# A change to a kernel

A Trainium2 kernel in raw Bass. Each change is traced through the code before it is run; then its result is given, and at the end why.

## The inputs

From the reference program:

~~~python
D_MODEL = 1024
BATCH = 1
SEQ = 1024
DEPTH = 2
CTX_LEN = 256
GRID_W = 64
HEAD_DIM = 64
A_Q_HEADS = 8
A_KV_HEADS = 2
A_GROUP = A_Q_HEADS // A_KV_HEADS
WINDOW = 128
ATTN_BLOCK = 128
ROPE_BASE = 10000.0
GLA_HEADS = 4
GLA_DK = 64
GLA_DV = 128
GLA_RANK = 16
GLA_TAU = 16.0
GLA_CHUNK = 64
A_Q_W = A_Q_HEADS * HEAD_DIM
A_KV_W = A_KV_HEADS * HEAD_DIM
GLA_K_W = GLA_HEADS * GLA_DK
GLA_V_W = GLA_HEADS * GLA_DV
EVEN_SPLITS = (A_Q_W, A_KV_W, A_KV_W, GLA_K_W, GLA_K_W, GLA_V_W, GLA_V_W, 2 * GLA_RANK)
EVEN_IN = sum(EVEN_SPLITS)
MIX_W = A_Q_W + GLA_V_W
CONV_W = 3
N_GROUPS = 4
EXPERTS_PER_GROUP = 8
N_EXPERTS = N_GROUPS * EXPERTS_PER_GROUP
TOP_K = 2
D_EXPERT = 512
MOE_BLOCK = 128
N_EVEN = (DEPTH + 1) // 2
N_ODD = DEPTH // 2
DEEPNORM_ALPHA = (2.0 * DEPTH) ** 0.25
DEEPNORM_BETA = (8.0 * DEPTH) ** -0.25
LN_EPS = 1e-5
RMS_EPS = 1e-6
kernel_name = 'hybrid_dit_swa_gla_shortconv_hmoe'
_drawn_inputs = setup_inputs
def setup_inputs(seed: int = 0) -> dict:
    key = jax.random.key(seed)
    ks = jax.random.split(key, 25)
    D = D_MODEL
    def nrm(k, shape, s):
        return jax.random.normal(k, shape, jnp.float32) * s
    return {
        'x': nrm(ks[0], (BATCH, SEQ, D), 1.0),
        'c': nrm(ks[1], (BATCH, D), 1.0),
        'ctx': nrm(ks[2], (BATCH, CTX_LEN, D), 1.0),
        'c_ctx': nrm(ks[3], (D,), 1.0),
        'w_in_even': nrm(ks[4], (N_EVEN, D, EVEN_IN), D ** -0.5),
        'w_out_even': nrm(ks[5], (N_EVEN, MIX_W, D), MIX_W ** -0.5 * DEEPNORM_BETA),
        'attn_sink': nrm(ks[6], (N_EVEN, A_Q_HEADS), 1.0),
        'gla_wa2': nrm(ks[7], (N_EVEN, 2, GLA_RANK, GLA_K_W), GLA_RANK ** -0.5),
        'gla_ba': nrm(ks[8], (N_EVEN, 2, GLA_K_W), 0.1),
        'gla_norm_w': 1.0 + nrm(ks[9], (N_EVEN, GLA_V_W), 0.02),
        'w_in_odd': nrm(ks[10], (N_ODD, D, 3 * D), D ** -0.5),
        'conv_w': nrm(ks[11], (N_ODD, CONV_W, D), CONV_W ** -0.5),
        'conv_b': nrm(ks[12], (N_ODD, D), 0.02),
        'w_out_odd': nrm(ks[13], (N_ODD, D, D), D ** -0.5 * DEEPNORM_BETA),
        'ada_w': nrm(ks[14], (DEPTH, D, 6 * D), 0.5 * D ** -0.5),
        'ada_b': nrm(ks[15], (DEPTH, 6 * D), 0.02),
        'ln_w': 1.0 + nrm(ks[16], (DEPTH, 2, D), 0.02),
        'ln_b': nrm(ks[17], (DEPTH, 2, D), 0.02),
        'router_wg': nrm(ks[18], (DEPTH, D, N_GROUPS), D ** -0.5),
        'router_bg': nrm(ks[19], (DEPTH, N_GROUPS), 0.01),
        'router_we': nrm(ks[20], (DEPTH, D, N_EXPERTS), D ** -0.5),
        'router_be': nrm(ks[21], (DEPTH, N_EXPERTS), 0.01),
        'moe_w1': nrm(ks[22], (DEPTH, N_EXPERTS, D, D_EXPERT), D ** -0.5),
        'moe_w3': nrm(ks[23], (DEPTH, N_EXPERTS, D, D_EXPERT), D ** -0.5),
        'moe_w2': nrm(ks[24], (DEPTH, N_EXPERTS, D_EXPERT, D), D_EXPERT ** -0.5 * DEEPNORM_BETA),
    }
def setup_inputs(seed=0):
    import zlib
    import numpy as np
    out = dict(_drawn_inputs(seed))
    spreads = {}
    factors = {'ctx': 7.578,
     'c_ctx': 4.34,
     'attn_sink': 64.0,
     'gla_wa2': 6.463,
     'gla_ba': 8.0,
     'gla_norm_w': 64.0,
     'conv_b': 21.867,
     'ada_b': 3.816,
     'router_bg': 58.212,
     'router_be': 56.04}
    for name, (base, spread) in spreads.items():
        noise = np.random.default_rng([zlib.crc32(name.encode()), seed]).standard_normal(out[name].shape)
        drawn = base * np.exp(spread * noise) if base else spread * noise
        out[name] = __import__('jax').numpy.asarray(drawn.astype(out[name].dtype))
    for name, factor in factors.items():
        out[name] = (out[name] * factor).astype(out[name].dtype)
    return out
~~~

## The kernel

This version passes the check below. Parts that the changes do not touch are left out, as marked.

~~~python
from contextlib import ExitStack
import numpy as np
import concourse.bass as bass
from concourse import mybir
D, SEQ, CTX, DEPTH = 1024, 1024, 256, 2
P = 128
NT, NTC = SEQ // P, (SEQ + CTX) // P
KC = D // P
EVEN_IN = 2336
Q0, K0, V0, GQ0, GK0, GV0, R0, G0 = 0, 512, 640, 768, 1024, 1280, 1792, 2304
HEADS, HD = 8, 64
GH, DV = 4, 128
# ... lines 13 to 45 left out
        _, _, _slot, BEFORE[_n] = _held.pop(0)
# ... lines 47 to 60 left out
C_AT, _n = {}, 0
for _name, _w in C_LAYOUT:
    C_AT[_name] = (_n, _n + _w)
    _n += _w
C_W = _n
# ... lines 66 to 110 left out
def program(nc, T, out):
    f32, i32 = mybir.dt.float32, mybir.dt.int32
    ALU, ACT, AX = mybir.AluOpType, mybir.ActivationFunctionType, mybir.AxisListType
    MUL, ADD, SUB, MAX, MIN = ALU.mult, ALU.add, ALU.subtract, ALU.max, ALU.min
    ctx = ExitStack()
    with ctx:
        sems = {}
        def S(name):
            if name not in sems:
                sems[name] = ctx.enter_context(nc.semaphore(name))
            return sems[name]
        def sb(name, shape, dt=f32):
            return ctx.enter_context(nc.sbuf_tensor(name, shape, dt))
        def hold(eng):
            eng.sem_inc(S("held"), 1)
# ... lines 126 to 131 left out
            def wait(self):
                self.eng.wait_ge(self.sem, self.n)
        bigA = sb("bigA", [P, 24576])
        bigB = sb("bigB", [P, 10240])
        bigC = sb("bigC", [P, 8192])
        cst = sb("cst", [P, C_W])
        gate = sb("gate", [P, 2, D])
# ... lines 139 to 141 left out
        normw = sb("normw", [P, GH * DV])
        alpha_i = sb("alpha_i", [P, P])
        lowT = sb("lowT", [P, NTC * P])[:, :].rearrange("p (t i) -> p t i", t=NTC)
# ... lines 145 to 147 left out
        def bank(b, n=1):
            return banks[b // 2][:, (b % 2) * 512:(b % 2 + n) * 512]
# ... lines 150 to 153 left out
        def at(big, off, *shape):
            n = int(np.prod(shape))
            v = big[:, off:off + n]
            if len(shape) == 1:
                return v
            names = "abcd"[:len(shape)]
            return v.rearrange(f"p ({' '.join(names)}) -> p {' '.join(names)}", **dict(zip(names[1:], shape[1:])))
# ... lines 161 to 182 left out
        convp = col(32).rearrange("p (m c) -> p m c", m=4)
# ... lines 184 to 264 left out
        lane_is = [at(bigB, 1024, NT, P), at(bigB, 3072, NT, P)]
        step_is = at(bigB, 7392, 16, TABLE)
        first_key, first_is = bigB[:, 6200:6216], at(bigB, 3072, NT, P)
# ... lines 268 to 276 stand in the diff
            return 2 * q + (c if s == 0 else 1 - c)
        PAIRS, SLOTS_ALL = 4 * NT, 4 * NT + 4
        def pair_at(p):
            n, r = p // 4, p % 4
            keys = [(k, t) for k, t in enumerate((n - 1, n, NT, NT + 1, n + 1)) if 0 <= t < NT or 2 <= k < 4]
# ... lines 282 to 288 left out
        def run_over(eng, n_over, block_):
            with eng.Fori(0, OVER // OVER_TURN) as i:
# ... lines 291 to 310 left out
        def unit_of(g, t):
            return units.index((g, t))
# ... lines 313 to 319 left out
        def normed_mod(i):
            return lncol[:, i, 1], lncol[:, i, 0]
        def logits_at(t):
# ... lines 323 to 328 stand in the diff
        def _(sp):
            def load(dst, src, name, **how):
                sp.dma_start(dst, src, **how).then_inc(S(name), 16)
            def x_tile(t):
                if t >= 3:
                    sp.wait_ge(S("u_T"), t - 2)
                src = T["x"][0, t * P:(t + 1) * P, :] if t < NT else T["ctx"][0, (t - NT) * P:(t - NT + 1) * P, :]
                load(xring[t % 3], src, f"x_in{t % 3}")
            load(craw[:, 0, :], T["c"].rearrange("o (p k) -> (o p) k", k=KC), "cond_in")
            load(craw[:, 1, :], T["c_ctx"].rearrange("(p k) -> p k", k=KC), "cond_in")
            ada_k = [T["ada_w"][l].rearrange("(p k) n -> p k n", k=KC) for l in range(DEPTH)]
            for n in range(4):
                if n == 3:
                    x_tile(0)
                load(ada_first[:, 2 * n:2 * n + 2, :], ada_k[0][:, 2 * n:2 * n + 2, 0:2 * D], f"ada_in{n}")
                if n == 0:
                    load(cst[:, 0:C_FIRST], T["const_f"][:, 0:C_FIRST], "const_in")
# ... lines 346 to 410 left out
            def piece(l, n):
# ... lines 412 to 424 left out
                src = T[("moe_w1", "moe_w3", "moe_w2")[m]][l].rearrange("e (p h k) n -> p e h (k n)", p=P, h=2)[:, :, h]
                if q < 2:
                    src = src[:, q, :]
                else:
                    e = sp.value_load(order[0:1, q:q + 1], min_val=0, max_val=NE - 1)
                    src = src[:, bass.ds(e, 1), :].squeeze(1)
                slot = SLOT_OF[m, h, q][0]
                if slot >= 12:
                    dst = bigC[:, 2048 * (slot - 12):2048 * (slot - 11)]
                else:
                    b0, b1 = SLOT_BLOCKS[slot]
                    dst = bigA[:, D * b0:D * (b0 + 2)]
                    if b1 != b0 + 1:
                        dst, src = blocks[:, b0:b1 + 1:b1 - b0, :], src.rearrange("p (b n) -> p b n", b=2)
# ... lines 439 to 455 left out
            for l in range(DEPTH):
# ... lines 457 to 473 left out
                with sp.Fori(0, OVER // OVER_TURN) as i:
                    with sp.If(OVER_TURN * i < n_over):
                        sp.wait_ge(S(f"h_mm{l}"), 4 * NB)
                        sp.wait_ge(S(f"y_mm{l}"), NB)
                        for o in [OVER_TURN * i + j for j in range(OVER_TURN)]:
                            e = sp.value_load(ov[0:1, bass.ds(o, 1)], min_val=0, max_val=NE - 1)
                            for m, name in enumerate(("moe_w1", "moe_w3", "moe_w2")):
                                src = T[name][l].rearrange("e (p k) n -> p e (k n)", p=P)
# ... lines 482 to 485 left out
                                hold(sp)
                                load((w13_over[0], w13_over[1], w2_over)[m].rearrange("p k n -> p (k n)"), src[:, bass.ds(e, 1), :].squeeze(1), f"w_over{l}_{m}")
                            sp.wait_ge(S(f"y_over{l}"), 16 * (o + 1))
# ... lines 489 to 495 stand in the diff
                    rows = y_dram[l][t * 2 * P:(t + 1) * 2 * P, :].rearrange("(p k) n -> p k n", k=2)
                    if t == 0:
                        load(pair[:, 0, :, 0:512], rows[:, :, 0:512], "pair_in0")
                        load(pair[:, 0, :, 512:], rows[:, :, 512:], "x_in2")
                    else:
# ... lines 501 to 530 stand in the diff
        def _(pe):
            mm, tp = nc.tensor.matmul, nc.tensor.transpose
            def transposes(src, b, n=KC):
                for k in range(n):
                    last = tp(bank(b + k // 4)[:, (k % 4) * P:(k % 4 + 1) * P], cols(src, n)[:, k, :], ident)
                return last
            def fill(b, n):
                for _ in range(n):
                    mm(bank(b), cc("ones"), cst[:, 0:512], start=True, stop=True, skip_group_check=True)
            pe.wait_ge(S("cond_ok"), 1)
            for k in range(KC):
                if k % 2 == 0:
                    pe.wait_ge(S(f"ada_in{k // 2}"), 16)
                for n in range(4):
                    last = mm(bank(0)[32 * n:32 * n + 32, :], cond[:, k, :], ada_first[:, k, n * 512:(n + 1) * 512],
# ... lines 546 to 593 left out
            def side(t):
# ... lines 595 to 602 left out
                if t < NT:
                    pe.wait_ge(S("rope"), t + 1)
                    for r in range(4):
                        for g in range(2):
                            mm(bank(b)[HD * g:HD * g + HD, r * P:(r + 1) * P],
                               proj[:, t, (4 * g + r) * HD:(4 * g + r + 1) * HD], ident, start=True, stop=True,
                               skip_group_check=True)
# ... lines 610 to 640 left out
            def scores(p):
# ... lines 642 to 645 left out
                for c0, c1, t in parts:
# ... lines 647 to 649 left out
                    for g in range(2):
                        last = mm(banks[g][:, c0:c1], proj[HD * g:HD * g + HD, n, r * P:(r + 1) * P],
                                  kT[HD * g:HD * g + HD, t:t + (c1 - c0) // P, :], start=True, stop=True,
                                  skip_group_check=True)
# ... lines 654 to 669 left out
            def values(p):
# ... lines 671 to 675 left out
                for k, t in keys:
                    for g in range(2):
                        last = mm(bank(4)[HD * g:HD * g + HD, r * P:(r + 1) * P], proj[:, t, V0 + g * HD:V0 + (g + 1) * HD],
                                  prT[:, p % 2, g, k * P:(k + 1) * P], start=(k == keys[0][0]), stop=(k == keys[-1][0]),
                                  skip_group_check=True)
# ... lines 681 to 712 left out
            def gla_first(slot):
# ... lines 714 to 731 left out
                elif stage == 3:
                    pe.wait_ge(S("g_am"), 2 * m + 2)
                    for u in range(2):
                        for s in range(2):
                            for r in range(2):
                                h = 2 * r + u
                                mm(bank((5, 7)[u])[:, (2 * s + r) * DV:(2 * s + r + 1) * DV], amat[:, u, s, r, :],
                                   proj[:, ts[s], GV0 + h * DV:GV0 + (h + 1) * DV], start=(s == r == 0), stop=False,
                                   skip_group_check=True)
            def gla_second(slot):
# ... lines 742 to 761 left out
                else:
                    pe.wait_ge(S("g_st"), 4 + 2 * m + 1)
                    for s in range(2):
                        for r in range(2):
                            for c in range(2):
                                for u in range(2):
                                    rows = slice(HD * u, HD * u + HD)
                                    last = mm(bank((5, 7)[u])[64 * c:64 * c + 64, (2 * s + r) * DV:(2 * s + r + 1) * DV],
                                              exp_b[rows, s, r, 64 * c:64 * c + 64],
                                              states[rows, s, state_at(s, c, m % 2), r, :], start=False, stop=True,
                                              skip_group_check=True)
# ... lines 773 to 784 left out
            def rows_T(l, t):
                pe.wait_ge(S("nrm"), 2 * l * NT + t + 1)
                n = l * (2 * NT) + t
                if t:
                    pe.wait_ge(S("tile_a"), n)
                    pe.wait_ge(S("tile_d"), n)
                transposes(hh[:, t], 6).then_inc(S("tile_T"), 1)
            def logits(l, t):
# ... lines 793 to 795 left out
                dst = logits_at(t)
                mm(dst, cc("ones")[0:1, :], rbias[0:1, :], start=True, stop=False)
                pe.wait_ge(S("tile_a"), n + 1)
                pe.wait_ge(S("tile_d"), n + 1)
                for k in range(KC):
                    last = mm(dst, hT[l][t % 2][k], wr[:, k, :], start=False, stop=(k == KC - 1))
                if t in (SEL - 1, NT - 1):
# ... lines 803 to 827 stand in the diff
                for n in range(2):
                    odd_part(t, n, 0, KC).then_inc(S("out_mm"), 1)
                    if n == 0:
# ... lines 831 to 839 left out
            def mixed_product(t):
                def half(k0, lhs):
                    for n in range(2):
                        for k in range(4):
                            last = mm(bank(2 * (t % 2) + n), lhs[:, k, :], wout[k0 + k][:, n * 512:(n + 1) * 512],
                                      start=(k0 + k == 0), stop=(k0 + k == KC - 1), skip_group_check=True)
                        if k0:
                            last.then_inc(S("out_mm"), 1)
# ... lines 848 to 872 left out
            def moe(l):
# ... lines 874 to 880 left out
                mm(bank(3)[0:NE, NE:NE + 4], ahead[:, NT, :], cc("ones")[:, 0:4], start=True, stop=True,
                   skip_group_check=True).then_inc(S("route_mm"), 1)
# ... lines 883 to 892 left out
                mm(bank(5)[0:1, NE:2 * NE], cc("ones")[0:NE, 0:1], rows4[:, 3 * NE:], start=True, stop=True,
                   skip_group_check=True).then_inc(S("route_mm"), 1)
# ... lines 895 to 900 left out
                def gathered_T(b, j, loads, at_=2):
                    pe.wait_ge(S(f"xg_in{l}_{j}"), 16 * loads)
# ... lines 903 to 960 left out
                def block_of(i, j):
# ... lines 962 to 964 left out
                    for m in range(2):
                        pe.wait_ge(S(f"w_over{l}_{m}"), 16 * (b + 1 - NB))
                        for k in range(KC):
                            last = mm(bank(m), xT[:, j, k, :], w13_over[m][:, k, :], start=(k == 0), stop=(k == KC - 1))
# ... lines 969 to 974 left out
                    for n in range(2):
                        for k in range(DE // P):
                            last = mm(bank(6 + n), gT[:, k, :], w2_over[:, k, n * 512:(n + 1) * 512], start=(k == 0),
# ... lines 978 to 994 stand in the diff
                if t < 2:
                    pe.wait_ge(S(f"x_in{t}"), (128, 112)[t] + 16 * (l + 1))
                else:
                    pe.wait_ge(S(f"pair_in{t % 2}"), 112 * l + 16 + 32 * (t // 2))
                    pe.wait_ge(S("nrm"), NT * (2 * l + 1) + t - 1)
                for n in range(2):
                    mm(bank(sum_at(t) + n), alpha_i[:, :], hback[:, t % 2, n * 512:(n + 1) * 512], start=True, stop=False,
                       skip_group_check=True)
# ... lines 1003 to 1016 left out
            def stream_T(t):
# ... lines 1018 to 1021 left out
                else:
                    pe.wait_ge(S("tile_a"), n - 1)
                    pe.wait_ge(S("tile_d"), n - 1)
# ... lines 1025 to 1028 left out
            gate_rows(2, diag1[:, 0], 2)
            for t in range(NT):
                combined(0, t)
                if t == 0:
# ... lines 1033 to 1046 stand in the diff
            last_rows(1)
            moe(1)
            for t in range(2):
                residual_part(1, t)
# ... lines 1051 to 1053 left out
        def _(act):
            A = Steps(act, "act_step")
            go = nc.scalar.activation
            def modulated(dst, b, mod, done, k0=0, k1=4):
                shift, scale = mod
                for k in range(k0, k1):
                    last = go(dst[k], bank(b + k // 4)[:, (k % 4) * P:(k % 4 + 1) * P], ACT.Identity,
                              bias=shift[:, k:k + 1], scale=scale[:, k:k + 1])
                last.then_inc(S(done), 1)
            def gate_row(n, j, b):
                act.wait_ge(S("gate_rows"), n + 1)
                dst = gate[:, j, :].rearrange("p (q k) -> p k q", k=KC)
# ... lines 1066 to 1069 left out
            go(condx, craw, ACT.Exp, scale=-1.0).then_inc(S("cond_a"), 1)
            act.wait_ge(S("ada_mm"), 1)
            go(mrow, bank(0), ACT.Copy).then_inc(S("cond_a"), 1)
            act.wait_ge(S("cond_ok"), 2)
            def u_tile(t):
                act.wait_ge(S("u_T"), t + 1)
                dst, mod = parts(uT[:, :, t * P:(t + 1) * P]), mod_of(0, 0, int(t >= NT))
# ... lines 1077 to 1081 left out
            for n, (g, t) in enumerate(units):
                if by_act(n):
                    lo, w = unit_cols(g, t)
                    act.wait_ge(S("proj_mm"), n + 1)
                    go(proj[:, t, lo:lo + w], bank(n % 3)[:, 0:w], ACT.Copy).then_inc(S("proj_a"), 1)
# ... lines 1087 to 1091 left out
                if 0 <= n - side_from < NT:
                    t = n - side_from
                    act.wait_ge(S("side_T"), t + 1)
                    go(proj[:, t, 0:512], bank(4 + 2 * (t % 2)), ACT.Copy).then_inc(S("q_ev"), 1)
                if n == last_unit[3]:
                    for t in range(NT):
# ... lines 1098 to 1100 left out
                        go(r_gate, r_gate, ACT.Silu).then_inc(S("r_silu"), 1)
                if n in lots:
# ... lines 1103 to 1112 left out
                    for home in homes:
                        go(home, home, ACT.Ln, bias=1.0).then_inc(S("gate_ln"), 1)
# ... lines 1115 to 1121 left out
            def probs_out(p, g):
# ... lines 1123 to 1126 left out
                go(prT[:, p % 2, g, lo:384], bank(1)[:, P + lo:512], ACT.Copy).then_inc(S("pt_a"), 1)
            def decays(n, lat):
# ... lines 1129 to 1140 left out
                go(exp_rest[:, :, :].rearrange("p s k -> p (s k)"), bank(6), ACT.Exp).then_inc(S("g_rest"), 1)
            for slot in range(SLOTS_ALL):
# ... lines 1143 to 1148 left out
                if 3 <= slot < PAIRS + 3 and (slot - 3) % 4 == 3:
                    n = (slot - 3) // 4
                    act.wait_ge(S("pv_mm"), slot - 2)
                    go(proj[:, n, 0:512], bank(4), ACT.Copy).then_inc(S("o_ev"), 1)
# ... lines 1153 to 1166 left out
            go(rms, ms, ACT.Sqrt, bias=epsc[:, 1:2], scale=1.0 / DV).then_inc(S("rms_a"), 1)
            def ln(norm, t, src):
                j, n = t % 2, NT * norm + t
                act.wait_ge(S("var"), n + 1)
                go(sd[:, j:j + 1], mv[:, j, 1:2], ACT.Sqrt, bias=epsc[:, 0:1]).then_inc(S("sd"), 1)
                act.wait_ge(S("nmr"), n + 1)
                go(hh[:, t], src, ACT.Identity, bias=nm[:, j:j + 1], scale=rs[:, j:j + 1]).then_inc(S("nrm"), 1)
            def moe(l):
                act.wait_ge(S("route_d"), l + 1)
                go(g_exp, g_dif, ACT.Exp)
                go(ex, dlt, ACT.Exp).then_inc(S("route_a"), 1)
# ... lines 1178 to 1180 left out
                def silu(b):
                    act.wait_ge(S(f"h_mm{l}"), 4 * b + 2)
                    go(sg, bank(0), ACT.Silu).then_inc(S(f"silu_a{l}"), 1)
                def gated(b):
                    act.wait_ge(S(f"g_T{l}"), b + 1)
                    go(gT[:, 0:2, :].rearrange("p k i -> p (k i)"), bank(4)[:, 0:256], ACT.Copy).then_inc(S(f"gT_ev{l}"), 1)
# ... lines 1187 to 1209 left out
                modulated(hT[l][t % 2], 6, normed_mod(2 * l), "tile_a")
            def mixed_T(t):
                act.wait_ge(S("mix_T"), t + 1)
                if t >= 2:
                    act.wait_ge(S("out_mm"), 2 * t - 2)
                go(mixT[:, t % 2].rearrange("p k i -> p (k i)"), bank(4), ACT.Copy).then_inc(S("mix_a"), 1)
# ... lines 1216 to 1226 left out
            def stream_T(t):
                act.wait_ge(S("tile_T"), NT + t + 1)
                modulated(parts(u1T[:, :, t * P:(t + 1) * P]), (2, 6)[t % 2], normed_mod(1), "tile_a")
            gate_row(2, 0, 2)
            for t in range(NT):
                combined(0, t)
                if t == 0:
                    gate_row(3, 1, 6)
# ... lines 1235 to 1250 stand in the diff
                ln(2, t, zt1[t % 2])
            router_rows(1, NT - 1)
            moe(1)
            for t in range(NT):
                combined(1, t)
        @block.vector
        def _(dve):
            V = Steps(dve, "dve_step")
# ... lines 1259 to 1263 left out
            def modulated(dst, b, mod, done):
                shift, scale = mod
                for k in range(4, KC):
                    last = v.tensor_scalar(dst[k], bank(b + 1)[:, (k - 4) * P:(k - 3) * P],
# ... lines 1268 to 1286 left out
            v.sem_inc(S("cond_ok"), 1)
# ... lines 1288 to 1295 left out
            for r in range(10):
                for n in range(4):
                    dve.wait_ge(S(f"ada_in{n}"), 16 * (r + 2))
                    for k in range(2 * n, 2 * n + 2):
                        part = ada_ring[n][:, k % 2, :]
# ... lines 1301 to 1305 left out
                    v.sem_inc(S("ada_use"), 1)
                    if r and n % 2:
                        vector_sum(2 * (r - 1) + n // 2)
                v.sem_inc(S("acc_ok"), 1)
# ... lines 1310 to 1336 left out
            def side_out(t):
# ... lines 1338 to 1342 left out
                v.tensor_copy(lowT[0:32, t, :], bank(b)[0:32, P:2 * P]).then_inc(S("k_ev"), 1)
            dve.wait_ge(S("const_in"), 32)
            for n, (g, t) in enumerate(units):
# ... lines 1346 to 1355 left out
                if n in lots_d:
                    lo, hi = lots_d[n]
                    for i in range(lo, hi):
                        home = gates_log[gate_order[i]]
                        dve.wait_ge(S("gate_ln"), i + 1)
                        v.scalar_tensor_tensor(home, bank(3 + i - lo), 0.0, home, MIN, SUB).then_inc(S("gate_d"), 1)
# ... lines 1362 to 1379 left out
            def carry(n, f, b):
# ... lines 1381 to 1385 left out
                src, dst = 2 * q + f, (2 * q + 1, 2 * (1 - q))[f]
# ... lines 1387 to 1408 left out
            def gla_sum(m):
                dve.wait_ge(S("g_o"), m + 1)
                dve.wait_ge(S("g_oe_a"), NT // 2)
                for u in range(2):
                    for s in range(2):
                        dst = mixG[gla_tiles(m)[s]].rearrange("p (r u v) -> p u r v", r=2, u=2)[:, u]
# ... lines 1415 to 1488 left out
            def residual(l, t, z, x):
                j = t % 2
                if t >= 2:
                    dve.wait_ge(S("nrm"), 2 * l * NT + t - 1)
# ... lines 1493 to 1499 stand in the diff
                        V(last)
                        V.wait()
                    else:
# ... lines 1503 to 1545 left out
            def moe(l):
# ... lines 1547 to 1557 left out
                v.sem_inc(S("routed"), 1)
                v.sem_inc(S("route_d"), 1)
# ... lines 1560 to 1725 left out
            def affine(l, t):
                if t == 0:
                    dve.wait_ge(S("ln_in"), 32 * (2 * l + 2))
                dve.wait_ge(S("nrm"), NT * (2 * l + 1) + t + 1)
                V(v.tensor_tensor(hh[:, t], hh[:, t], lnw, MUL))
                V.wait()
                v.tensor_tensor(hh[:, t], hh[:, t], lnb, ADD).then_inc(S("ln"), 1)
            def router_rows(l, t):
                dve.wait_ge(S("tile_T"), 2 * NT * l + t + 1)
                modulated(hT[l][t % 2], 6, normed_mod(2 * l), "tile_d")
# ... lines 1736 to 1746 left out
            def stream_T(t):
                dve.wait_ge(S("tile_T"), NT + t + 1)
                modulated(parts(u1T[:, :, t * P:(t + 1) * P]), (2, 6)[t % 2], normed_mod(1), "tile_d")
            for t in range(NT):
                combined(0, t)
# ... lines 1752 to 1783 stand in the diff
                if t:
                    router_rows(1, t - 1)
                residual(1, t, zt1, hh[:, t])
                ln_stats(2, t)
# ... lines 1788 to 1790 left out
            for t in range(NT):
                combined(1, t)
                if t:
                    affine(1, t - 1)
            affine(1, NT - 1)
        @block.gpsimd
        def _(pool):
            G = Steps(pool, "pool_step")
            pool.memset(lowT[32:33, :, :], 1.0).then_inc(S("r_norm"), 1)
            pool.wait_ge(S("r_norm"), 1)
            pool.wait_ge(S("wa2_in"), 208)
            for t in range(NT):
                pool.wait_ge(S("r_silu"), t + 1)
                r_gate = proj[:, t, R0:R0 + 512]
                pool.tensor_tensor(r_gate, r_gate, normw[:, :], MUL).then_inc(S("r_norm"), 1)
# ... lines 1806 to 1852 left out
            def ln(l, t):
# ... lines 1854 to 1857 left out
                G.wait()
                pool.tensor_tensor(hh[:, t], hh[:, t], lnb, ADD).then_inc(S("ln"), 1)
            def moe(l):
                pool.wait_ge(S("routed"), 8 * l + 3)
                pool.wait_ge(S("h_out"), l * 16 * NT + 16 * NT)
                def gather(j, rows):
                    pool.indirect_dma_start(out=xg[:, j], out_offset=None, in_=h_dram[l],
                                            in_offset=bass.IndirectOffsetOnAxis(ap=rows, axis=0),
                                            bounds_check=SEQ - 1, oob_is_err=False).then_inc(S(f"xg_in{l}_{j}"), 16)
# ... lines 1867 to 1886 left out
                for j in range(2):
                    pool.wait_ge(S(f"xg_in{l}_{j}"), 16 * (NB // 2 + 1))
                pool.sem_inc(S(f"over_step{l}"), 6)
                def block_of(i, j):
                    b = 2 * i + j
                    pool.wait_ge(S(f"y_out{j}"), 16 * (NB // 2) * (l + 1))
                    pool.tensor_copy(sidx[:, j:j + 1], rows_of[:, bass.ds(b, 1)]).then_inc(S(f"over_step{l}"), 1)
                    pool.tensor_copy(gidx[:, j:j + 1], tok[:, bass.ds(b + 2, 1)]).then_inc(S(f"over_step{l}"), 1)
# ... lines 1895 to 1901 left out
                    pool.wait_ge(S(f"xg_in{l}_{j}"), 16 * (i + 2))
                    pool.wait_ge(S(f"y_over{l}"), 16 * (b + 1 - NB))
                    pool.sem_inc(S(f"over_step{l}"), 1)
                run_over(pool, n_over, block_of)
# ... lines 1906 to 1911 stand in the diff
GLA_SCALE = 64 ** -0.5
_INS = ["x", "c", "ctx", "c_ctx", "w_in_even", "w_out_even", "attn_sink", "gla_wa2", "gla_ba", "gla_norm_w", "w_in_odd",
        "conv_w", "conv_b", "w_out_odd", "ada_w", "ada_b", "ln_w", "ln_b", "router_wg", "router_bg", "router_we",
        "router_be", "moe_w1", "moe_w3", "moe_w2"]
def kernel(**inputs):
# ... lines 1917 to 1919 left out
    arrays, T = {}, {}
    tables = {"const_f": constants(), "const_i": row_numbers(), "const_t": np.full((TABLE * P, 1), ROWS, np.int32)}
    for name in _INS + list(tables):
        a = np.ascontiguousarray(inputs[name] if name in inputs else tables[name])
        arrays[f"in_{name}"] = a
        T[name] = nc.dram_tensor(f"in_{name}", a.shape, mybir.dt.from_np(a.dtype), kind="ExternalInput").ap()
    out = nc.dram_tensor("out_0", (1, SEQ, D), mybir.dt.float32, kind="ExternalOutput").ap()
    program(nc, T, out)
    r = _run(nc, [arrays], core_ids=[0])
    return r.results[0]["out_0"]
~~~

## The check

Each version is built for the chip and then run in the instruction-level simulator with its race detector on. The run must end, and the outputs must be finite and agree with the reference within bounds. A version can fail by a data race, a semaphore race, a deadlock, NaN or inf, wrong values, a read of memory that it has not written, or a refusal by the build. The simulator fills memory that was never written with NaN and refuses most reads of bytes that still belong to an earlier tile.

## Change 1, to the kernel above

~~~diff
--- before.py
+++ after.py
@@ -268,9 +268,15 @@
         slot_f, lane_f, step_f = (at(bigB, 6144 + 16 * n, 16) for n in range(3))
         u1T = at(bigB, 0, KC, SEQ)
         zT = at(bigA, 4096, KC, SEQ)
-        wc = at(bigA, 12288, 2, 3, KC, P)
-        conv_in = at(bigA, 18432, 2, SEQ + 2)
-        conv_b2, conv_u, conv_y = at(bigA, 0, 2, SEQ), at(bigA, 2048, 2, 512), at(bigA, 3072, SEQ)
+        wc = [at(bigA, 12288 + 2560 * j, KC, 2 * P) for j in range(2)]
+        wc_s1 = [at(bigA, 12288 + 2560 * j + 2048, 4, P) for j in range(2)]
+        conv_in = at(bigA, 0, 2, SEQ + 2)
+        part1, part2, part5 = normw[:, :], [at(bigA, 2304 + 512 * j, 512) for j in range(2)], at(bigA, 3328, 512)
+        conv_y = cst[:, C_AT["cos"][0]:C_AT["cos"][0] + SEQ]
+        SETS = [(cp, m) for cp in range(KC // 2) for m in (1, 2, 0)]
+        SUM_BANK, SIDE_BANK, CROSS_BANK = (4, 0), (5, 1), (2, 3)
+        u_sum2, u_sum3 = at(bigA, 17408, 4, 512), at(bigA, 19456, 4, 512)
+        u_sum4 = [at(bigA, 23552, 2, 512), lowT[:, 0:8, :].rearrange("p (k h) i -> p k (h i)", k=2)]
         wout1 = at(bigB, 0, KC, D)
         block = ctx.enter_context(nc.Block())
         def state_at(s, c, q):
@@ -323,6 +329,24 @@
             return bank(5)[:, t * 36:(t + 1) * 36] if t < SEL else bank(4)[:, (t - SEL) * 36:(t - SEL + 1) * 36]
         def parts(ap):
             return [ap[:, k, :] for k in range(KC)]
+        conv_order = [(s, n) for s in range(2) for n in (1, 2)]
+        for _s in range(len(SETS)):
+            conv_order += [(_s, n) for n in ((1, 2) if _s >= 2 else ()) + (6, 5, 7, 3, 4)]
+        copy_order = [(s, n) for s, (_, m) in enumerate(SETS) for n in ((1, 2, 5) if m == 2 else (1, 2, 5, 4))]
+        sum_order = [(s, n) for s, (_, m) in enumerate(SETS) for n in ((11, 22, 12, 21) if m == 2 else (11, 22, 12))]
+        def made(s, n):
+            return S("conv_mm"), conv_order.index((s, n)) + 1
+        def copied(s, n):
+            return S("conv_a"), copy_order.index((s, n)) + 1
+        def summed(s, n):
+            return S("conv_d"), sum_order.index((s, n)) + 1
+        def c21_done(s):
+            return summed(s, 21) if SETS[s][1] == 2 else copied(s, 4)
+        def conv_dst(s, row, half):
+            cp, m = SETS[s]
+            if m == 0:
+                return zT[:, 2 * cp + row, 512 * half:512 * half + 512]
+            return conv_in[:, row, 1 + 512 * half:513 + 512 * half]
         def cols(ap, n=KC):
             return ap.rearrange("p (q k) -> p k q", k=n)
         @block.sync
@@ -489,7 +513,10 @@
                             hold(sp)
                 for j in range(2):
                     sp.wait_ge(S(f"y_out{j}"), 16 * (NB // 2) * (l + 1))
-                w_odd = T["w_in_odd"][0].rearrange("(p k) (m c n) -> p m k c n", k=KC, m=3, n=P)
+                w_odd = T["w_in_odd"][0].rearrange("(p k) (m c n) -> p m k c n", k=KC, m=3, n=2 * P)
+                def conv_weights(s):
+                    cp, m = SETS[s]
+                    load(wc[s % 2], w_odd[:, m, :, cp, :], f"wc_in{s % 2}")
                 for t in range(NT):
                     if t >= 2:
                         sp.wait_ge(S("comb"), l * NT + t - 1)
@@ -501,30 +528,26 @@
                         load(pair[:, t % 2], rows, f"pair_in{t % 2}")
                     if t >= 2:
                         load(hback[:, t % 2], h_dram[l][t * P:(t + 1) * P, :], f"pair_in{t % 2}")
-                    if l == 0 and 1 <= t < NT - 1:
-                        c, m = (t - 1) // 3, (t - 1) % 3
-                        load(wc[:, c, m], w_odd[:, m, :, c, :], f"wc_in{c}")
+                    if l == 0 and t in (1, 3):
+                        conv_weights(t // 2)
                 if l == DEPTH - 1:
                     for t in range(NT):
                         sp.wait_ge(S("ln"), (2 * l + 1) * NT + t + 1)
                         sp.dma_start(out[0, t * P:(t + 1) * P, :], hh[:, t]).then_inc(S("out_done"), 16)
                     sp.wait_ge(S("out_done"), 16 * NT)
                     return
+                for s in range(2, len(SETS)):
+                    sp.wait_ge(*made(s - 2, 4))
+                    conv_weights(s)
                 sp.wait_ge(S("ln"), 2 * NT)
                 ln_params(1, 0)
                 router(1)
-                with sp.Fori(0, NT // 2 - 1) as i:
-                    for j in range(2):
-                        c = 2 * i + j
-                        sp.wait_ge(S("conv_mm"), 2 * c + 2)
-                        for m in range(3):
-                            load(wc[:, j, m], w_odd[:, m, :, bass.ds(c + 2, 1), :].squeeze(2), f"wc_in{j}")
                 w_o = T["w_out_odd"][0].rearrange("(k p) n -> p k n", p=P)
-                sp.wait_ge(S("conv_mm"), 15)
+                sp.wait_ge(*made(len(SETS) - 1, 2))
                 load(wout1[:, :, 0:512], w_o[:, :, 0:512], "wout_in")
-                sp.wait_ge(S("conv_mm"), 16)
+                sp.wait_ge(*made(len(SETS) - 1, 3))
                 load(wout1[:, :, 512:], w_o[:, :, 512:], "wout_g")
-                sp.wait_ge(S("z_ok"), KC + 2)
+                sp.wait_ge(S("z_ok"), KC)
                 for n in range(EARLY[1]):
                     piece(1, n)
         @block.tensor
@@ -803,25 +826,26 @@
                     last.then_inc(S("route_mm"), 1)
             def last_rows(l):
                 pe.wait_ge(S("res"), l * NT + NT - 1)
-                fill(0, 2)
+                fill(2 * l, 2)
                 rows_T(l, NT - 1)
-                fill(0, 1)
+                fill(2 * l, 1)
                 logits(l, NT - 1)
             def odd_part(t, n, k0, k1):
                 for k in range(k0, k1):
-                    last = mm(bank(2 * (t % 2) + n), zT[:, k, t * P:(t + 1) * P], wout1[:, k, n * 512:(n + 1) * 512],
+                    last = mm(bank(2 * ((t + 1) % 2) + n), zT[:, k, t * P:(t + 1) * P], wout1[:, k, n * 512:(n + 1) * 512],
                               start=(k == 0), stop=(k == KC - 1))
                 return last
             def odd_first():
-                pe.wait_ge(S("conv_a"), 2 * KC + 1)
-                pe.wait_ge(S("z_ok"), KC + 1)
+                pe.wait_ge(*summed(len(SETS) - 1, 12))
+                pe.wait_ge(S("z_ok"), KC - 2)
                 pe.wait_ge(S("wout_in"), 80)
-                odd_part(0, 0, 0, KC - 1)
+                odd_part(0, 0, 0, KC - 2)
                 pe.wait_ge(S("wout_g"), 32)
-                odd_part(0, 1, 0, KC - 1)
-                pe.wait_ge(S("z_ok"), KC + 2)
+                odd_part(0, 1, 0, KC - 2)
+                pe.wait_ge(*copied(len(SETS) - 1, 4))
+                pe.wait_ge(S("z_ok"), KC)
                 for n in range(2):
-                    odd_part(0, n, KC - 1, KC).then_inc(S("out_mm"), 1)
+                    odd_part(0, n, KC - 2, KC).then_inc(S("out_mm"), 1)
             def odd_product(t):
                 if t >= 2:
                     pe.wait_ge(S("res"), NT + t - 1)
@@ -978,17 +1002,36 @@
                                       stop=(k == DE // P - 1))
                     last.then_inc(S(f"y_mm{l}"), 1)
                 run_over(pe, n_over, block_of)
-            def conv_chunk(i, j):
-                c = 2 * i + j
-                pe.wait_ge(S(f"wc_in{j}"), 48 * (i + 1))
-                for half in range(2):
-                    pe.wait_ge(S("conv_a"), 2 * c + half + 1)
-                    pe.wait_ge(S("conv_d"), 2 * c + half + 1)
-                    for m in range(3):
-                        for k in range(KC):
-                            last = mm(bank(3 * half + m), wc[:, j, m, k, :], u1T[:, k, half * 512:(half + 1) * 512],
-                                      start=(k == 0), stop=(k == KC - 1))
-                    last.then_inc(S("conv_mm"), 1)
+            def product(s, b, lhs, rhs, first):
+                for k in range(4):
+                    last = mm(bank(b[s % 2]), lhs[:, k, :], rhs(k), start=(first and k == 0), stop=(k == 3),
+                              skip_group_check=True)
+                last.then_inc(S("conv_mm"), 1)
+            def quarter(s, row, half):
+                return wc[s % 2][:, 4 * half:4 * half + 4, row * P:(row + 1) * P]
+            def conv_first(s):
+                pe.wait_ge(S(f"wc_in{s % 2}"), 16 * (s // 2 + 1))
+                if s >= 2:
+                    pe.wait_ge(*c21_done(s - 2))
+                product(s, SUM_BANK, quarter(s, 0, 0), lambda k: u1T[:, k, 0:512], True)
+                if s >= 2:
+                    pe.wait_ge(*summed(s - 2, 11))
+                product(s, SIDE_BANK, quarter(s, 0, 1), lambda k: u1T[:, 4 + k, 0:512], True)
+            def conv_rest(s):
+                pe.wait_ge(S("u_sums"), 4)
+                pe.wait_ge(*copied(s, 1))
+                pe.wait_ge(S("w_sum"), 3 * s + 2)
+                product(s, SUM_BANK, quarter(s, 0, 0), lambda k: u_sum2[:, k, :], False)
+                if s >= 2:
+                    pe.wait_ge(*summed(s - 2, 12))
+                product(s, CROSS_BANK, wc_s1[s % 2], lambda k: u1T[:, k, 512:], True)
+                pe.wait_ge(*copied(s, 2))
+                product(s, SUM_BANK, quarter(s, 1, 0), lambda k: u_sum3[:, k, :], False)
+                pe.wait_ge(*copied(s, 5))
+                pe.wait_ge(S("w_sum"), 3 * s + 3)
+                product(s, CROSS_BANK, quarter(s, 0, 1), lambda k: u1T[:, 4 + k, 512:], False)
+                pe.wait_ge(*summed(s, 22))
+                product(s, SUM_BANK, quarter(s, 1, 1), lambda k: u_sum4[k // 2][:, k % 2, :], False)
             def sum_at(t):
                 return (4, 0)[t % 2]
             def residual_part(l, t):
@@ -1033,14 +1076,15 @@
                     gate_rows(3, diag1[:, 1], 6)
                 if t:
                     stream_T(t - 1)
-            fill(4, 2)
+            pe.wait_ge(S("tile_a"), NT + 4)
+            pe.wait_ge(S("tile_d"), NT + 4)
+            conv_first(0)
             stream_T(NT - 1)
-            fill(4, 1)
-            pe.wait_ge(S("tile_a"), 2 * NT)
-            pe.wait_ge(S("tile_d"), 2 * NT)
-            with pe.Fori(0, KC // 2) as i:
-                for j in range(2):
-                    conv_chunk(i, j)
+            conv_first(1)
+            for s in range(len(SETS)):
+                if s >= 2:
+                    conv_first(s)
+                conv_rest(s)
             odd_first()
             for t in range(1, NT):
                 odd_product(t)
@@ -1235,16 +1279,27 @@
                 if t:
                     stream_T(t - 1)
             stream_T(NT - 1)
-            act.sem_inc(S("conv_a"), 2)
-            with act.Fori(0, KC // 2) as i:
-                for j in range(2):
-                    c = 2 * i + j
-                    for half in range(2):
-                        act.wait_ge(S("conv_mm"), 2 * c + half + 1)
-                        if half == 0:
-                            act.wait_ge(S("z_ok"), c + 1)
-                        go(conv_u[:, half], bank(3 * half + 1), ACT.Copy)
-                        go(conv_b2[:, j, half * 512:(half + 1) * 512], bank(3 * half), ACT.Copy).then_inc(S("conv_a"), 1)
+            def conv_copies(s):
+                cp, m = SETS[s]
+                act.wait_ge(*made(s, 1))
+                if s:
+                    act.wait_ge(*summed(s - 1, 11))
+                go(part1, bank(SUM_BANK[s % 2]), ACT.Copy).then_inc(S("conv_a"), 1)
+                act.wait_ge(*made(s, 6))
+                if s >= 2:
+                    act.wait_ge(*summed(s - 2, 12))
+                go(part2[s % 2], bank(SUM_BANK[s % 2]), ACT.Copy).then_inc(S("conv_a"), 1)
+                act.wait_ge(*made(s, 5))
+                if s:
+                    act.wait_ge(*summed(s - 1, 22))
+                go(part5, bank(CROSS_BANK[s % 2]), ACT.Copy).then_inc(S("conv_a"), 1)
+                if m != 2:
+                    act.wait_ge(*made(s, 4))
+                    if m == 1 and cp:
+                        act.wait_ge(S("z_ok"), 2 * cp)
+                    go(conv_dst(s, 1, 0), bank(SUM_BANK[s % 2]), ACT.Copy).then_inc(S("conv_a"), 1)
+            for s in range(len(SETS)):
+                conv_copies(s)
             for t in range(NT):
                 if t:
                     router_rows(1, t - 1)
@@ -1493,7 +1548,7 @@
                 for n in range(2):
                     part = slice(n * 512, (n + 1) * 512)
                     dve.wait_ge(S("out_mm"), 2 * (l * NT + t) + n + 1)
-                    V(v.tensor_tensor(z[j][:, part], bank(2 * j + n), gate[:, 0, part], MUL))
+                    V(v.tensor_tensor(z[j][:, part], bank(2 * ((t + l) % 2) + n), gate[:, 0, part], MUL))
                     V.wait()
                     last = v.scalar_tensor_tensor(z[j][:, part], x[:, part], ALPHA, z[j][:, part], MUL, ADD)
                     if n == 0:
@@ -1752,32 +1807,83 @@
                 if t:
                     stream_T(t - 1)
             stream_T(NT - 1)
+            dve.wait_ge(S("tile_a"), 2 * NT)
+            dve.wait_ge(S("tile_d"), 2 * NT)
+            tok7 = slice(3 * P, 4 * P)
+            far7 = slice(7 * P, 8 * P)
+            V(v.tensor_tensor(u_sum3[:, :, tok7], u1T[:, 4:, far7], u1T[:, 0:4, far7], SUB))
+            V.wait()
+            V(v.tensor_tensor(u1T[:, 0:4, far7], u1T[:, 0:4, far7], u1T[:, 0:4, tok7], SUB))
+            V.wait()
+            V(v.tensor_tensor(u_sum2[:, :, tok7], u1T[:, 4:, far7], u1T[:, 0:4, far7], SUB))
+            V.wait()
+            for h in range(2):
+                V(v.tensor_tensor(u_sum4[h][:, :, tok7], u1T[:, 4 + 2 * h:6 + 2 * h, tok7], u_sum2[:, 2 * h:2 * h + 2, tok7], SUB))
+            V.wait()
+            v.sem_inc(S("u_sums"), 1)
             dve.wait_ge(S("wa2_in"), 208)
             for j in range(2):
-                v.memset(conv_in[:, j, 0:1], 0.0)
+                V(v.memset(conv_in[:, j, 0:1], 0.0))
                 V(v.memset(conv_in[:, j, SEQ + 1:SEQ + 2], 0.0))
             V.wait()
-            v.sem_inc(S("conv_d"), 2)
-            v.sem_inc(S("z_ok"), 2)
-            for t in range(NT):
-                affine(0, t)
-            with dve.Fori(0, KC // 2) as i:
-                for j in range(2):
-                    c = 2 * i + j
-                    for half in range(2):
-                        dve.wait_ge(S("conv_a"), 2 * c + half + 3)
-                        v.tensor_tensor(conv_in[:, j, 1 + half * 512:513 + half * 512], bank(3 * half + 2),
-                                        conv_u[:, half], MUL).then_inc(S("conv_d"), 1)
-                    dve.wait_ge(S("conv_d"), 2 * c + 4)
-                    def par(m):
-                        return convp[:, m, bass.ds(c, 1)]
-                    v.tensor_scalar(conv_y, conv_in[:, j, 0:SEQ], par(0), None, MUL).then_inc(S("taps"), 1)
-                    dve.wait_ge(S("taps"), 3 * c + 1)
-                    v.scalar_tensor_tensor(conv_y, conv_in[:, j, 1:SEQ + 1], par(1), conv_y, MUL, ADD).then_inc(S("taps"), 1)
-                    dve.wait_ge(S("taps"), 3 * c + 2)
-                    v.scalar_tensor_tensor(conv_y, conv_in[:, j, 2:SEQ + 2], par(2), conv_y, MUL, ADD).then_inc(S("taps"), 1)
-                    dve.wait_ge(S("taps"), 3 * c + 3)
-                    v.scalar_tensor_tensor(zT[:, c, :], conv_y, par(3), conv_b2[:, j], ADD, MUL).then_inc(S("z_ok"), 1)
+            def tap(c, n):
+                par = convp[:, n, c:c + 1]
+                src = conv_in[:, c % 2, n:n + SEQ]
+                if n == 0:
+                    V(v.tensor_scalar(conv_y, src, par, None, MUL))
+                else:
+                    V(v.scalar_tensor_tensor(conv_y, src, par, conv_y, MUL, ADD))
+                V.wait()
+            def z_rows(c):
+                v.scalar_tensor_tensor(zT[:, c, :], conv_y, convp[:, 3, c:c + 1], zT[:, c, :], ADD, MUL).then_inc(S("z_ok"), 1)
+            def gathered_sum(s, row, half, part, b):
+                dst = conv_dst(s, row, half)
+                if SETS[s][1] != 2:
+                    v.tensor_tensor(dst, part, bank(b[s % 2]), ADD).then_inc(S("conv_d"), 1)
+                    return
+                V(v.tensor_tensor(part, part, bank(b[s % 2]), ADD))
+                V.wait()
+                v.tensor_tensor(dst, dst, part, MUL).then_inc(S("conv_d"), 1)
+            def conv_set(s):
+                cp, m = SETS[s]
+                if m == 1 and cp:
+                    gated_taps(cp - 1)
+                dve.wait_ge(*made(s, 2))
+                dve.wait_ge(*copied(s, 1))
+                if m == 2:
+                    dve.wait_ge(*summed(s - 1, 12))
+                    dve.wait_ge(*c21_done(s - 1))
+                gathered_sum(s, 0, 0, part1, SIDE_BANK)
+                if m == 0:
+                    dve.wait_ge(*summed(s - 1, 12))
+                    dve.wait_ge(*c21_done(s - 1))
+                    for n in range(3):
+                        tap(2 * cp, n)
+                else:
+                    affine(0, 2 * cp + m - 1)
+                dve.wait_ge(*made(s, 7))
+                dve.wait_ge(*copied(s, 5))
+                gathered_sum(s, 1, 1, part5, SUM_BANK)
+                dve.wait_ge(*made(s, 3))
+                dve.wait_ge(*copied(s, 2))
+                gathered_sum(s, 0, 1, part2[s % 2], CROSS_BANK)
+                if m == 2:
+                    dve.wait_ge(*made(s, 4))
+                    dst = conv_dst(s, 1, 0)
+                    v.tensor_tensor(dst, dst, bank(SUM_BANK[s % 2]), MUL).then_inc(S("conv_d"), 1)
+            def gated_taps(cp):
+                s = 3 * cp + 2
+                dve.wait_ge(*summed(s, 12))
+                z_rows(2 * cp)
+                dve.wait_ge(S("z_ok"), 2 * cp + 1)
+                for n in range(3):
+                    tap(2 * cp + 1, n)
+                dve.wait_ge(*c21_done(s))
+                z_rows(2 * cp + 1)
+                dve.wait_ge(S("z_ok"), 2 * cp + 2)
+            for s in range(len(SETS)):
+                conv_set(s)
+            gated_taps(KC // 2 - 1)
             for t in range(NT):
                 if t == NT - 1:
                     select(1, 0, SEL)
@@ -1906,6 +2012,42 @@
             for t in range(NT):
                 ln(0, t)
             moe(0)
+            def weight_sums(s):
+                w = wc[s % 2]
+                pool.wait_ge(S(f"wc_in{s % 2}"), 16 * (s // 2 + 1))
+                G(pool.tensor_tensor(wc_s1[s % 2], w[:, 0:4, P:], w[:, 4:, P:], ADD))
+                G.wait()
+                pool.tensor_tensor(w[:, 0:4, P:], w[:, 0:4, 0:P], w[:, 0:4, P:], SUB).then_inc(S("w_sum"), 1)
+            def weight_sums_late(s):
+                w = wc[s % 2]
+                pool.wait_ge(S("w_sum"), 3 * s + 1)
+                pool.wait_ge(*made(s, 1))
+                pool.tensor_tensor(w[:, 0:4, 0:P], wc_s1[s % 2], w[:, 0:4, 0:P], SUB).then_inc(S("w_sum"), 1)
+                pool.wait_ge(S("w_sum"), 3 * s + 2)
+                pool.wait_ge(*made(s, 2))
+                pool.tensor_tensor(w[:, 4:, 0:P], w[:, 4:, 0:P], w[:, 0:4, 0:P], SUB).then_inc(S("w_sum"), 1)
+            def token_sums(t):
+                near, far = slice((t - 4) * P, (t - 3) * P), slice(t * P, (t + 1) * P)
+                pool.wait_ge(S("tile_a"), NT + t + 1)
+                pool.wait_ge(S("tile_d"), NT + t + 1)
+                G(pool.tensor_tensor(u_sum3[:, :, near], u1T[:, 4:, far], u1T[:, 0:4, far], SUB))
+                G.wait()
+                G(pool.tensor_tensor(u1T[:, 0:4, far], u1T[:, 0:4, far], u1T[:, 0:4, near], SUB))
+                G.wait()
+                G(pool.tensor_tensor(u_sum2[:, :, near], u1T[:, 4:, far], u1T[:, 0:4, far], SUB))
+                G.wait()
+                for h in range(2):
+                    G(pool.tensor_tensor(u_sum4[h][:, :, near], u1T[:, 4 + 2 * h:6 + 2 * h, near],
+                                         u_sum2[:, 2 * h:2 * h + 2, near], SUB))
+                G.wait()
+                pool.sem_inc(S("u_sums"), 1)
+            weight_sums(0)
+            for t in range(4, NT - 1):
+                token_sums(t)
+            weight_sums_late(0)
+            for s in range(1, len(SETS)):
+                weight_sums(s)
+                weight_sums_late(s)
             for t in range(NT):
                 ln(1, t)
             moe(1)
~~~

### Trace

1. Hunks in the diff's order.
 - Declarations: `wc` becomes two weight buffers (bigA 12288 and 14848, 2048 wide) plus `wc_s1` (512 each). conv_in moves to bigA 0..2052. part2 is 2304..3328 and part5 3328..3840; part1 is normw; conv_y is cst from "cos". u_sum2 is 17408..19456, u_sum3 19456..21504, and u_sum4 is 23552..24576 plus lowT. SUM banks are (4,0), SIDE (5,1), CROSS (2,3).
 - Counting helpers for conv_mm, conv_a and conv_d; `conv_dst`.
 - SP: per-set weight loads on wc_in0/1; wout waits; z_ok loses its offset of 2.
 - PE: fill bank `2 * l`, odd products on swapped banks, product code, new issue order.
 - ACT: `conv_copies`. DVE: the swapped residual bank, token 7 sums, taps. Pool: weight and token sums.

2. Algebra. With A11, A12 the two contraction halves of weight row 0, A21, A22 those of row 1, and B11, B12, B21, B22 the input quarters, Pool forms S1=A21+A22, S3=A11-A21, S2=S1-A11 and S4=A12-S2. The token sums give T3=B22-B12, T1=B12-B11 in place, T2=B22-T1, and u_sum4=B21-T2. SUM receives A11·B11, then S2·T2, S3·T3 and A22·u_sum4. That is P1+P6+P7-P4, so C21. part1 plus SIDE is C11. part5 plus SUM after product 7 is P1+P6+P7+P5=C22. part2 plus CROSS is P1+P6+P5+P3=C12. The signs agree.

3. Do the counters match the issue order? conv_order begins (0,1),(0,2),(1,1),(1,2), as `conv_first(0)`, `stream_T(NT - 1)`, `conv_first(1)` issue. Set 0 then takes 6,5,7,3,4 = counts 5..9; set 2 takes 1,2 = 15,16, then 17..21; set 11 ends at 84. PE issues the same. ACT emits 1,2,5 and, unless m==2, 4. DVE emits 11,22,12 and, for m==2, 21. Both match their lists. z_ok comes only from z_rows, 8 in all, which fits `KC` and `KC - 2`.

4. Weight buffers: can an in-place sum overwrite an operand still in use? Pool overwrites A11 after `made(s, 1)` and A12 after `made(s, 2)`. PE asks w_sum 3s+2 before S2 and 3s+3 before S4; S1 and S3 lie before 3s+1. Set 2's load waits made(0,4), the last product of set 0; the Trainium skill's TensorE page states matmuls complete in program order. Set 10 waits made(8,4) likewise. wc_in0 reaches 16 for s=0, 32 for s=2 and 96 for s=10, with one load in flight each time. Pool's own chain waits on G or w_sum at each dependent step, as the skill's GPSIMD page demands across cores. The accesses are closed on all twelve sets.

5. Token sums. Pool takes t=4,5,6 after tile_a and tile_d of NT+t+1; DVE takes t=7 after both reach 16. Each near block of u_sum2, u_sum3 and u_sum4 is therefore written, four blocks of 128 making 512. u_sums gets 3 from Pool and 1 from DVE, and PE asks for 4, the full total, so no subset can satisfy the wait. T1 overwrites only columns 512 and up, while conv_first reads 0..511. The lowT view groups 8 tiles as 2 by 4, giving [P,2,512]; h covers k 2h and 2h+1, as `u_sum4[k // 2][:, k % 2, :]` reads.

6. Early PE start: is bank 4 still held by combined(0,6)? sum_at(6)=4 and sum_at(7)=0. PE runs stream_T(6) first, and its input is the normalised hh[6], produced from that bank's result. conv_first(0) additionally waits NT+4, so tokens 0..511 stand in u1T. conv_first(1) on banks 0,1 comes after stream_T(7), by the same dependency. stream_T's own wait line is left out; normalised rows cannot be transposed otherwise. Banks 2,3 carried stream_T(6); u_sums includes DVE's wait for tile_a=16. That settles the bank handover.

7. Could a reader meet PE in an accumulating bank, which the skill's PSUM page calls a collision error? Product 6 waits copied(s,1), 7 waits copied(s,2), 3 waits copied(s,5), 4 waits summed(s,22). Reuse two sets later waits c21_done, summed 11 and summed 12. ACT copy 4 and DVE 22 share SUM, but made(s,4) lies behind summed(s,22). Each bank has one group whose first matmul clears the bits and whose later ones add; the intermediate stop changes nothing by that page.

8. SBUF scratch. part1 is rewritten after summed(s-1,11), part5 after summed(s-1,22), part2 after summed(s-2,12). ACT's conv_in row 1 write for m==1 waits z_ok 2cp; DVE's own row writes follow taps that end in V.wait. For m==2, `dve.wait_ge(*summed(s - 1, 12))` and c21_done(s-1) cover the multiplicands. z_rows(2cp) waits summed(s,12), z_rows(2cp+1) waits c21_done, and conv_y is retaken only after the matching z_ok. Its first use has no earlier DVE reader in this phase. All inputs are fp32, with one PSUM operand each.

9. Cycles? For s=11, PE's P4 needs summed(11,22); DVE gets there after summed(11,11), three taps needing summed(10,21), and made(11,7). PE's product 7 needs copied(11,2), and ACT needs only summed(9,12). For s=3 (m==1), ACT's copy 4 needs z_ok=2; DVE runs gated_taps(0) before set 3's sums, needing copied(2,4), and PE's P4 of set 2 hangs on summed(2,22), already past. affine is called once for each t 0..7 across m=1,2, so SP's `ln` wait of 16 is met. No loop of waits appears.

10. Tail. wout1's first half overlays tokens 0..511, whose last PE reader is product 2 of set 11; the second half waits made(11,3), behind product 5. odd_first writes banks 2,3 after summed(11,12), then waits copied(11,4) and z_ok 8 before t=1 takes banks 0,1. DVE reads `2 * ((t + l) % 2) + n`, equal to (t+1)%2 for l=1 and unchanged for l=0. fill(2,..) in last_rows(1) follows res 15, so t=6 on banks 2,3 is read; t=7 is on 0,1. SP's later bigA pieces wait z_ok 8, after every scratch read.

11. Borrowed homes: are normw, lowT, the cos columns and bigA 20484..21504 and 23552..24576 free? normw and lowT serve only layer 0's mixer in the printed lines. The fill that reads cst[:, 0:512] runs before the conv or after z_ok 8. C_LAYOUT and the other bigA views are left out; nothing printed claims these bytes.

12. Weighing. Values, counts, banks and waits close. The riskiest new access is Pool's in-place overwrite of `w[:, 4:, 0:P]`, closed by `pool.wait_ge(*made(s, 2))` and PE's w_sum 3s+3. The remaining doubt is the unseen aliasing of step 11. Forecast: the version should pass.

Verdict before the run: it passes the check (chance of passing: 82 in 100).

### Result

The version passed the check. It also gave the right result on a Trainium2 chip.

## Why change 1 passed

A near version failed with a data race:

~~~text
PsumBankConflict: PSUM bank conflict (core 0): PE WRITE(bank0) and the earlier DVE READ(bank0) both use PSUM bank 0, partitions 0-31, and nothing orders them: the earlier instruction is DVE instruction #1406 and engine PE is only synchronized with DVE instructions through #1405.
Prior Instruction I-19931 : DVE TensorTensor wait:S[out_mm]>=31 out=[dt.float32@bigA_set+13312:[[24576, 128], [1, 512]]] in=[dt.float32@bank0_set:[[1024, 128], [1, 512]], dt.float32@gate_set:[[2048, 128], [1, 512]]] op=AluOpType.mult  update:S[dve_step]++1
[cut]
~~~

From that version to this one:

~~~diff
--- before.py
+++ after.py
@@ -827,7 +827,7 @@
             def last_rows(l):
                 pe.wait_ge(S("res"), l * NT + NT - 1)
-                fill(0, 2)
+                fill(2 * l, 2)
                 rows_T(l, NT - 1)
-                fill(0, 1)
+                fill(2 * l, 1)
                 logits(l, NT - 1)
             def odd_part(t, n, k0, k1):
~~~

It could most easily have broken at the layer 1 tail, where this change swaps the two bank pairs of the odd products. `odd_part` now writes `bank(2 * ((t + 1) % 2) + n)`, so t=6 is on banks 2,3 and t=7 on banks 0,1; DVE reads `bank(2 * ((t + l) % 2) + n)` to match. `last_rows(1)` waits `res` at 1*8+7 = 15, which covers the residuals of t=0..6 and not t=7. A fill issued there may overwrite only the pair of t=6. `fill(2 * l, 2)` gives bank 2 for l=1, and still bank 0 for l=0, where t=7 is on banks 2,3.

The near version kept `fill(0, 2)`. Its message names the pair: a PE write of bank 0 against a DVE multiply that waits `S[out_mm]>=31`, which is 2*(8+7)+0+1, the residual of t=7, n=0. PE was synchronized with DVE only through #1405, one instruction short of #1406. The first fill is the one left uncovered: the second follows `rows_T`, which waits `nrm` at 24, the normalised t=7.

The rule is in the message and in the Trainium skill's PSUM page: two engines on one bank and quadrant need an order. That page says the chip raises an error for such a collision; no chip run of the near version is shown.

The trace in hindsight. Step 10 decided it: "fill(2,..) in last_rows(1) follows res 15, so t=6 on banks 2,3 is read; t=7 is on 0,1." The counts hold. One step has false words: step 9 says "ACT needs only summed(9,12)"; that copy also waits `made(s, 6)`, and ACT's earlier copy of set 11 waits `summed(s - 1, 11)`. No cycle follows from either.

Step 6 rests on the left-out wait of PE's `stream_T`, and step 11 on the left-out `C_LAYOUT` and bigA views; the pass settles both for the simulator, and the separate chip run gave the right result. Step 12 named Pool's in-place weight sum as riskiest; the near run shows the fill's bank was a real one.

To carry over. When a change swaps which PSUM banks alternate tiles use, recheck every filler matmul on a fixed bank: compute which tile its preceding wait covers and which bank the uncovered tile is in, for each layer.
